# A change to a kernel

A Trainium2 kernel in raw Bass. Each change is traced through the code before it is run; then its result is given, and at the end why.

## The inputs

From the reference program:

~~~python
D_MODEL = 1024
BATCH = 1
SEQ = 512
DEPTH = 1
CTX_LEN = 256
GRID_W = 64
D_MIX = D_MODEL
RW_WIDTH = D_MIX // 2
RW_HEAD = 64
RW_HEADS = RW_WIDTH // RW_HEAD
DECAY_LORA = 64
AAA_LORA = 64
MLA_WIDTH = D_MIX - RW_WIDTH
MLA_HEADS = 8
QK_NOPE = 64
QK_ROPE = 32
QK_DIM = QK_NOPE + QK_ROPE
V_HEAD = MLA_WIDTH // MLA_HEADS
Q_LORA = 384
KV_LORA = 256
AXIS_DIM = QK_ROPE // 2
ROPE_THETA = 10000.0
Q_BLOCK = 128
NORM_EPS = 1e-6
LNX_EPS = 64e-5
ATTN_SCALE = QK_DIM ** -0.5
N_SHIFT = 3 * RW_WIDTH + 2 * DECAY_LORA + 2 * AAA_LORA
MLA_LAT = Q_LORA + KV_LORA + QK_ROPE
D_IN = N_SHIFT + RW_WIDTH + MLA_LAT + MLA_WIDTH
SPLITS = (N_SHIFT, N_SHIFT + RW_WIDTH, N_SHIFT + RW_WIDTH + MLA_LAT)
DEPTH_2 = 4
N_MIXERS = 3
HEAD_DIM = 64
MIX_WIDTH = D_MODEL
A_HEADS = 16
A_KV_HEADS = 4
A_GROUP = A_HEADS // A_KV_HEADS
A_IN = A_HEADS * HEAD_DIM + 2 * A_KV_HEADS * HEAD_DIM + MIX_WIDTH
B_HEADS = MIX_WIDTH // HEAD_DIM
WIN_H = 8
WIN_W = 16
C_HEADS = MIX_WIDTH // (2 * HEAD_DIM)
def setup_inputs(seed=0):
    out = dict(first_inputs(seed))
    for name, value in second_inputs(seed + 1).items():
        if name != "x":
            out[name + "_2"] = value
    return out
def setup_inputs(seed=0):
    import zlib
    import numpy as np
    out = dict(_drawn_inputs(seed))
    spreads = {}
    factors = {'ada_b': 3.98,
     'norm_g': 3.642,
     'rw_w2': 8.0,
     'rw_a0': 8.0,
     'rw_kk': 7.687,
     'rw_ka': 8.0,
     'rw_lnx_g': 8.0,
     'rw_lnx_b': 8.0,
     'mla_q_norm_g': 8.0,
     'mla_kv_norm_g': 8.0,
     'mla_w_uq': 4.961,
     'norm_g_2': 8.0,
     'ada_b_2': 7.901,
     'a_q_g_2': 8.0,
     'a_k_g_2': 8.0,
     'b_q_g_2': 8.0,
     'b_k_g_2': 8.0,
     'b_rpb_2': 8.0,
     'c_q_g_2': 8.0,
     'c_k_g_2': 8.0,
     'c_lam_q1_2': 64.0,
     'c_lam_k1_2': 64.0,
     'c_lam_q2_2': 7.788,
     'c_lam_k2_2': 22.007,
     'c_subln_g_2': 8.0}
    for name, (base, spread) in spreads.items():
        noise = np.random.default_rng([zlib.crc32(name.encode()), seed]).standard_normal(out[name].shape)
        drawn = base * np.exp(spread * noise) if base else spread * noise
        out[name] = jnp.asarray(drawn.astype(out[name].dtype))
    for name, factor in factors.items():
        out[name] = (out[name] * factor).astype(out[name].dtype)
    return out
~~~

## The kernel

This version passes the check below. Parts that the changes do not touch are left out, as marked.

~~~python
import math
from dataclasses import dataclass
from contextlib import ExitStack, contextmanager
import numpy as np
import concourse.bass as bass
from concourse import mybir
F32 = mybir.dt.float32
ALU = mybir.AluOpType
ACT = mybir.ActivationFunctionType
AX = mybir.AxisListType.X
P = 128
D = 1024
KT = D // P
SEQ, CTX = 512, 256
XT, CT = SEQ // P, CTX // P
NT = XT + CT
TOK = SEQ + CTX
GRID = 64
EPS = 1e-6
WCOLS = 512
# ... lines 21 to 23 left out
CH = 64
# ... lines 25 to 28 left out
Q_LORA, KV_LORA, QK_ROPE, QK_NOPE = 384, 256, 32, 64
# ... lines 30 to 62 left out
def shape_rope(axis):
# ... lines 64 to 66 left out
    row, col = (tok // GRID).astype(np.float32), (tok % GRID).astype(np.float32)
# ... lines 68 to 74 left out
    both = np.stack([c, s]).reshape(2, NT, P, 4 * n)
    return np.ascontiguousarray(both.transpose(2, 0, 1, 3))
def shape_window():
    col, key = np.arange(P) % QCOLS, np.arange(KCOLS)[None]
# ... lines 79 to 84 left out
def wide(ap, axis, n):
    a = ap.unsqueeze(axis)
    shape = list(a.shape)
    shape[axis] = n
    return a.broadcast_to(shape)
QCOLS, KCOLS, SPAN = 16, 32, 48
# ... lines 91 to 93 left out
class Counter:
    def __init__(self, sem):
        self.sem, self.base, self.count = sem, 0, 0
    def tick(self, n=1):
        self.count += n
        return self.sem, n
    def now(self):
        return self.sem, self.count
    def at(self, n):
        return self.sem, self.base + n
class Weights:
# ... lines 105 to 109 left out
        self.through = []
# ... lines 111 to 116 left out
    def send(self, sync, used=None):
        until = min((self.next if used is None else used) + self.SLOTS, len(self.chunks))
        while self.sent < until:
            n = self.sent
            src, rows, width = self.chunks[n]
            if n >= self.SLOTS:
                for semaphore, count in self.through[n - self.SLOTS]:
                    sync.wait_ge(semaphore, count)
# ... lines 125 to 127 left out
    def send_next(self, sync):
        src, rows, width = self.chunks[self.sent]
        for semaphore, count in self.through[self.sent - self.SLOTS]:
            sync.wait_ge(semaphore, count)
        dst = self.slots[self.sent % self.SLOTS][:, 0:rows * width].rearrange("p (k n) -> p k n", k=rows)
        sync.dma_start(dst, src).then_inc(self.loaded[self.sent % self.SLOTS].sem, 16)
        self.sent += 1
    def get(self, eng, again=None):
# ... lines 136 to 138 left out
        _, rows, width = self.chunks[n]
# ... lines 140 to 148 left out
        self.psum = self.stack.enter_context(nc.psum_tensor("psum", [P, 8 * 512], F32))
# ... lines 150 to 156 left out
    def bank(self, i, n=1):
        return self.psum[:, 512 * i:512 * (i + n)]
# ... lines 159 to 233 left out
    last = {}
# ... lines 235 to 243 left out
        last[v] = done
# ... lines 245 to 251 left out
def mod_operands(pr, dve, silu_w, pick, block, step, chunks=1):
# ... lines 253 to 259 left out
    at = 2 * (chunks - 1 - c)
# ... lines 261 to 266 left out
def mod_columns(pe, ps, rows, pick):
    n = pick.shape[1]
    for f in range(4):
        last = pe.matmul(ps[:, n * f:n * f + n], rows[:, P * f:P * f + P], pick[:, :], start=True, stop=True)
    return last
# ... lines 272 to 276 left out
def begin_stage(pr, out_t, bias_col, g_col):
# ... lines 278 to 282 left out
    with pr.stage() as (block, local):
        silu_w, pick = local("silu_wide", [P, KT, 32]), local("pick_rows", [P, 2])
# ... lines 285 to 293 left out
        def _(pe):
# ... lines 295 to 311 left out
            def columns(c):
                pe.wait_ge(*copied.at(c + 1))
                mod_columns(pe, sums(c), rows[:, c % 2, :], pick).then_inc(*turned.tick())
# ... lines 315 to 335 left out
        def _(act):
# ... lines 337 to 345 left out
            def move(i):
                act.wait_ge(*flipped.at(i + 1))
                act.activation(out_t[:, 4:KT, P * i:P * i + P],
                               pr.bank(2 * (i % 2) + 1).rearrange("p (f t) -> p f t", f=4), ACT.Copy).then_inc(*moved_a.tick())
            def copy_rows(c):
# ... lines 351 to 353 left out
                act.activation(rows[:, c % 2, :], pr.bank(4 + c % 2), ACT.Copy).then_inc(*copied.tick())
# ... lines 355 to 433 left out
def layer_in_stage(pr, layer, kind, ctx_out, q_t, k_t, v_s, z_s, follow=None):
# ... lines 435 to 442 left out
    units = []
# ... lines 444 to 468 left out
    with pr.stage() as (block, local):
# ... lines 470 to 473 left out
        at = 2 * WCOLS + (2 * NT * 64 if rope else 2 * 64)
# ... lines 475 to 492 left out
        def a_block(p, row, col):
            return pr.h_t[:, KH * col:KH * col + KH, P * (2 * p + row):P * (2 * p + row) + P]
# ... lines 495 to 605 left out
        def _(act):
            zs = 0
            def move(j):
# ... lines 609 to 620 left out
                act.activation(dst, src, ACT.Copy).then_inc(*moved.tick())
            def take_first(x):
# ... lines 623 to 625 left out
                act.activation(p1, part_of(2 * (plain + x), 0), ACT.Copy).then_inc(*p1_out.tick())
            def read_unit(i):
                nonlocal zs
                c, ck, part, t = units[i]
                wait_projected(act, i + 1)
                if ck in ("q", "k", "kv"):
# ... lines 632 to 636 left out
                    if ck == "kv":
                        act.activation(v_s[:, t, 0:256], ps(i)[:, 256:512], ACT.Copy)\
                            .then_inc(*v_copied.tick())
                elif ck == "v":
                    act.activation(v_dst(t, part), ps(i), ACT.Copy).then_inc(*v_copied.tick())
                else:
                    if zs >= 2:
                        act.wait_ge(*z_gated.at(zs - 1))
                    act.activation(z_s[:, t, WCOLS * part:WCOLS * part + WCOLS], ps(i)[:, :], ACT.Copy, scale=0.5)
                    act.activation(tanh_z[:, zs % 2, :], ps(i)[:, :], ACT.Tanh, scale=0.5).then_inc(*z_read.tick())
                    zs += 1
# ... lines 648 to 674 left out
        def _(pool):
# ... lines 676 to 712 left out
            def right_sums(c, piece):
                w = pr.weights.get(pool, w_next + c)
                ks = slice(2 * (piece // 4), 2 * (piece // 4) + 2)
                hs = slice(KH + 2 * (piece // 4), KH + 2 * (piece // 4) + 2)
# ... lines 717 to 761 left out
        def _(dve):
            steps = 0
            zs = 0
# ... lines 765 to 840 left out
            def gate_of(i):
                nonlocal zs
                c, ck, part, t = units[i]
                dve.wait_ge(*z_read.at(zs + 1))
                zv = z_s[:, t, WCOLS * part:WCOLS * part + WCOLS]
                dve.scalar_tensor_tensor(zv, tanh_z[:, zs % 2, :], 1.0, zv, ALU.add, ALU.mult)\
                    .then_inc(*z_gated.tick())
                zs += 1
# ... lines 849 to 932 left out
def pair_units(pairs):
    units, groups = [], []
    for pair in pairs:
        tiles, group = pair["tiles"], len(groups)
        if pair["joined"]:
            for x in range(2):
                units.append(dict(group=group, at=2 * P * x, joined=True, rows=64, tiles=tiles[2 * x:2 * x + 2]))
        else:
            for x, tile in enumerate(tiles):
                units.append(dict(group=group, at=P * x, joined=False, **tile))
        groups.append(dict(dst=pair["dst"], last=len(units) - 1, z=[t["z"] for t in tiles]))
    return units, groups
def pair_attention(pr, local, pairs, next_mod, spare=None, entry=None):
    (scored, maxed, exped, filled, taken_a, taken_v, summed, scaled, mixed, finished, operands) = (
        pr.counter(s) for s in (
            "at_scored", "at_maxed", "at_exped", "at_turned", "at_moved_a", "at_moved_v", "at_chained", "at_weighted",
            "at_mixed", "at_stored", "mod_operands"))
# ... lines 950 to 952 left out
    units, groups = pair_units(pairs)
    n, n_pairs = len(units), len(units) // 2
    by_rows = units[0]["rows"] == 64
    SIDE, OUT = pr.bank(6), pr.bank(7)
    rows_at = {(2 * c + 2 if n_pairs > 12 else c): c for c in range(6 if next_mod else 0)}
    columns_at = max(rows_at, default=-2) + 1
    gates_at = {g["last"] // 2: x for x, g in enumerate(groups)}
# ... lines 960 to 966 left out
    gate_t = local("gate_t", [P, SEQ])
# ... lines 968 to 970 left out
    if next_mod:
        mod_rows = local("mod_rows", [P, WCOLS])
        silu_w, pick = local("silu_wide", [P, KT, 42]), local("pick_rows", [P, 12])
# ... lines 974 to 983 left out
    def blocks_of(i):
        if joined(i):
            return [(m, CTX * t + P * kt) for m in range(2) for kt in range(2) for t in range(2)]
        kts = range(units[i]["keys"] // P)
        if i % 2:
            return [(m, P * kt) for m in (1, 0) for kt in kts]
        return [(m, P * kt) for kt in kts for m in range(2)]
# ... lines 991 to 1001 left out
    def tensor(pe, part):
# ... lines 1003 to 1005 left out
        def score(i, m, a, b):
            unit = units[i]
            if joined(i):
                tile = unit["tiles"][a // CTX]
                return pe.matmul(score_at(i, m)[:, a:b], tile["q"][m], tile["k"][m], start=True, stop=True)
            return pe.matmul(score_at(i, m)[:, a:b], unit["q"][m], unit["k"][m][:, a:b], start=True, stop=True)
        def score_pair(p):
            c, d = 2 * p, 2 * p + 1
            if joined(c):
                for i in (c, d):
                    if p:
                        wait_taken(p - 1, i - c if joined(2 * p - 1) else 2 * (i - c))
                    for a in range(0, SEQ, CTX):
                        for m in (1, 0):
                            last = score(i, m, a, a + CTX)
# ... lines 1021 to 1061 left out
        def side_free(p):
            before = [c for at, c in rows_at.items() if at < p]
            if before:
                pe.wait_ge(*rows_taken.at(max(before) + 1))
            if 0 <= columns_at < p:
                pe.wait_ge(*columns_out.at(1))
        def turn_pair(p):
            a, b = 2 * p, 2 * p + 1
            blocks = [prob[:, i % 2, m, at:at + P] for i in (a, b) for m, at in blocks_of(i)]
            zs = groups[gates_at[p]]["z"] if p in gates_at else []
            def wait_gates():
                pe.wait_ge(*scaled.at(b))
                if gates_at[p]:
                    pe.wait_ge(*finished.at(gates_at[p]))
                side_free(p)
            pe.wait_ge(*exped.at(2 * a + 2))
            low = [turn_bank(0, x // 8)[:, 64 * (x % 8):64 * (x % 8) + 64] for x in range(len(blocks))]
            high = [turn_bank(1, x // 8)[:, 64 * (x % 8):64 * (x % 8) + 64] for x in range(len(blocks))]
            low += [SIDE[:, 64 * x:64 * x + 64] for x in range(len(zs))]
            high += [OUT[:, 256 + 64 * x:256 + 64 * x + 64] for x in range(len(zs))]
            for x, block in enumerate(blocks + zs):
# ... lines 1083 to 1090 left out
                pe.transpose(low[x], block[0:64, :], pr.eye[0:64, 0:64])
                last = pe.transpose(high[x], block[64:128, :], pr.eye[64:128, 64:128])
                if x < len(blocks) and x % 8 == 7:
                    last.then_inc(*filled.tick())
            if zs:
                last.then_inc(*gates_turned.tick())
        def do_mix(i):
            unit = units[i]
            wait_taken(i // 2, steps(i // 2) - 1 if i % 2 else steps(i // 2) - 2)
            if unit["at"] == 0 and unit["group"]:
                pe.wait_ge(*finished.at(unit["group"]))
            if i % 2 == 0 and i // 2 in gates_at:
                pe.wait_ge(*gate_out.at(gates_at[i // 2] + 1))
            if joined(i):
                for kt in range(2):
                    for m in range(2):
                        x = turned_at(i, m, P * kt)
                        last = pe.matmul(OUT[64 * m:64 * m + 64, unit["at"]:unit["at"] + CTX], unit["tiles"][0]["v"][m][kt],
                                         prob_t[:, x:x + 2, :].rearrange("p x q -> p (x q)"), start=(kt == 0), stop=(kt == 1))
# ... lines 1110 to 1112 left out
            for kt in range(kts):
                for m in range(2):
                    last = pe.matmul(OUT[64 * m:64 * m + 64, unit["at"]:unit["at"] + P], unit["v"][m][kt],
                                     prob_t[:, turned_at(i, m, P * kt), :], start=(kt == 0), stop=(kt == kts - 1))
            last.then_inc(*mixed.tick())
        def wait_gates_out(p):
            done = [x for at, x in gates_at.items() if at <= p]
# ... lines 1120 to 1140 left out
        for p in range(n_pairs):
# ... lines 1142 to 1150 left out
            if p == columns_at:
                side_free(p)
                wait_gates_out(p)
                mod_columns(pe, SIDE[:, 0:48], mod_rows, pick).then_inc(*columns_done.tick())
    def scalar(act, part):
        def do_exp(i, m):
            act.wait_ge(*maxed.at(2 * i + 2 - m))
            if i >= 2:
                act.wait_ge(*filled.at(steps_before(i // 2 - 1) + steps(i // 2 - 1) - (0 if i % 2 else 1)))
            if joined(i):
                for t in range(2):
                    cols, x = slice(CTX * t, CTX * t + CTX), 2 * m + t
# ... lines 1163 to 1169 left out
        def take_step(p, e):
            act.wait_ge(*filled.at(steps_before(p) + e + 1))
# ... lines 1172 to 1174 left out
            act.activation(dst, src, ACT.Copy).then_inc(*taken_a.tick())
        def take_gate(group):
            if group:
                act.wait_ge(*finished.at(group))
            act.wait_ge(*gates_turned.at(group + 1))
            by_halves = gate_t[:, :].rearrange("p (x h q) -> p h x q", h=2, q=64)
            act.activation(by_halves[:, 0, :, :], SIDE[:, 0:256].rearrange("p (x q) -> p x q", q=64), ACT.Copy)
            act.activation(by_halves[:, 1, :, :], OUT[:, 256:512].rearrange("p (x q) -> p x q", q=64), ACT.Copy)\
# ... lines 1183 to 1190 left out
        for p in range(n_pairs):
            if 0 <= columns_at == p - 1:
                act.wait_ge(*columns_done.at(1))
                act.activation(pr.mod_sums[:, :, :].rearrange("p (c f) v -> p c f v", c=6),
                               SIDE[:, 0:48].rearrange("p (f c v) -> p c f v", c=6, v=2), ACT.Copy)\
# ... lines 1196 to 1204 left out
    def vector(dve, part, beside_second=None):
# ... lines 1206 to 1216 left out
        def do_inverse(i):
# ... lines 1218 to 1220 left out
            sums = slice(0, 4 if joined(i) else 2)
            dve.reciprocal(inv[:, i % 4, sums], total[:, i % 4, sums]).then_inc(*summed.tick())
        def take_step(p, e):
            dve.wait_ge(*filled.at(steps_before(p) + e + 1))
# ... lines 1225 to 1228 left out
        def finish(group):
            dve.wait_ge(*mixed.at(groups[group]["last"] + 1))
            dve.wait_ge(*gate_out.at(group + 1))
            dst = groups[group]["dst"]
            out, gate = OUT, gate_t[:, :]
            if units[groups[group]["last"]]["joined"]:
                out, gate = (x.rearrange("p (j q) -> p j q", j=2) for x in (out, gate))
            dve.tensor_tensor(dst, out, gate, ALU.mult).then_inc(*finished.tick())
# ... lines 1237 to 1242 left out
        for p in range(n_pairs):
# ... lines 1244 to 1256 left out
            if p == 0:
                if beside_second:
                    beside_second()
                if next_mod:
                    mod_operands(pr, dve, silu_w, pick, 1, operands, 6)
                do_inverse(0)
                do_inverse(1)
            if p in rows_at:
                c = rows_at[p]
                dve.wait_ge(*rows_done.at(c + 1))
                mod_take(dve, mod_rows[:, :], SIDE, c, rows_taken.at(max(c, 1))).then_inc(*rows_taken.tick())
        finish(len(groups) - 1)
# ... lines 1269 to 1312 left out
def window_pairs(q_t, k_t, v_s, v_mixed, z_s):
    pairs = []
    for j in range(8):
        rows = [slice(64 * m, 64 * m + 64) for m in range(2)]
        head = [slice(64 * (2 * j + m), 64 * (2 * j + m + 1)) for m in range(2)]
        tiles = [dict(window=None, keys=CTX, q=[q_t[s, j, P * t:P * t + P] for s in rows],
# ... lines 1319 to 1321 left out
        pairs.append(dict(pair=j, tiles=tiles, dst=q_t[:, j, SEQ:TOK], shape=lambda x: x))
    for j in range(8):
        rows = [slice(64 * m, 64 * m + 64) for m in range(2)]
        head = [slice(64 * (2 * j + m), 64 * (2 * j + m + 1)) for m in range(2)]
        tiles = []
        for t in range(XT):
# ... lines 1328 to 1338 left out
            tiles.append(dict(window=WINDOW_KIND[t], keys=2 * CTX, q=qs, k=ks, v=vs, z=z_s[:, t, P * j:P * j + P]))
        dst = q_t[:, j, 0:SEQ].rearrange("p (r t c) -> p t r c", t=XT, c=QCOLS)
        pairs.append(dict(pair=j, tiles=tiles, dst=dst,
                          shape=lambda x: x.rearrange("p (t r c) -> p t r c", t=XT, c=QCOLS)))
    return pairs
def window_attention(pr, local, entry, q_t, k_t, v_s, z_s):
    (scored, biased, maxed, exped, filled, emptied, summed, scaled, mixed, finished, operands) = (
        pr.counter(s) for s in (
            "at_scored", "at_weighted", "at_maxed", "at_exped", "at_turned", "at_moved_a", "at_chained",
            "at_combined", "at_mixed", "at_stored", "mod_operands"))
# ... lines 1349 to 1351 left out
    scratch = pr.h_t[:, :, :].rearrange("p k t -> p (k t)")
    v_mixed = scratch[:, 0:3 * D].rearrange("p (t n) -> p t n", t=3)
    prob_t = scratch[:, 3 * D:5 * D].rearrange("p (u h x q) -> p u h x q", u=2, h=2, x=8)
    pairs = window_pairs(q_t, k_t, v_s, v_mixed, z_s)
    units, groups = [], []
    for pair in pairs:
        for col, tile in enumerate(pair["tiles"]):
            units.append(dict(group=len(groups), pair=pair["pair"], col=col, last=col == len(pair["tiles"]) - 1, **tile))
        groups.append(dict(dst=pair["dst"], shape=pair["shape"], last=len(units) - 1, z=[t["z"] for t in pair["tiles"]]))
    n = len(units)
    first_x = min(i for i, u in enumerate(units) if u["window"] is not None)
    SPARE, OUT = pr.bank(6), pr.bank(7)
    rows_at = {4 + 2 * c: c for c in range(6)}
    mod_cols_at = max(rows_at)
    def kts(i):
        return units[i]["keys"] // P
    fills = {}
    for i in range(n + 1):
        if i < n:
            fills["probs", i] = len(fills) + 1
        if i and units[i - 1]["last"]:
            fills["gate", units[i - 1]["group"]] = len(fills) + 1
        if i == mod_cols_at:
            fills["mod_cols"] = len(fills) + 1
    def biased_by(i):
# ... lines 1377 to 1385 stand in the diff
    raw = entry.late[1][:, 0:16 * SPAN].rearrange("p (m r c) -> p m r c", m=2, r=8)
    window = local("window", [P, 3 * KCOLS + 2])
    neg_max = local("neg_max", [P, 4, 2])
    total = local("total", [P, 4, 2])
    inv = local("inv_total", [P, 4, 2])
    mod_rows = entry.late[0][:, WCOLS:2 * WCOLS]
    silu_w, pick = local("silu_wide", [P, KT, 42]), local("pick_rows", [P, 12])
    def table(x):
# ... lines 1394 to 1396 left out
    def beside(i, m):
        return pr.bank(2 * (i % 3) + m)[:, CTX:2 * CTX]
    def turned(i, half):
        return pr.bank(2 * (i % 3) + half)[:, 0:CTX * kts(i) // 2]
    def prob_of(i, m):
        return prob2[:, i % 2, :] if m else prob[:, i % 3, :]
    def tensor(pe, part):
        def wait_taken(i):
            pe.wait_ge(*emptied.at(fills["probs", i]))
        def do_score(i):
            if i >= 3:
                wait_taken(i - 3)
            sizes = [CTX] if i < first_x else [P, P, CTX]
# ... lines 1410 to 1421 left out
                    mod_row_sums(pe, beside(i, m), silu_w, w[:, :, 256 * m:256 * m + 256], rows_at[i], 6)\
                        .then_inc(*scored.tick())
                pr.weights.release(scored.at(2 * i + 2))
        def do_turn(i, group=None):
            zs = [] if group is None else groups[group]["z"]
            blocks = []
            if i < n:
                pe.wait_ge(*exped.at(2 * i + 2))
# ... lines 1430 to 1440 stand in the diff
                    last.then_inc(*low_turned.tick())
                if zs and blocks and x == len(low) - 1:
                    last.then_inc(*filled.tick())
                if not blocks:
                    continue
                if x == len(blocks):
                    pe.wait_ge(*low_turned.at(group + 1))
                last = pe.transpose(high[x][0], high[x][1][64:128, :], pr.eye[64:128, 64:128])
                if x == len(low) - 1:
                    last.then_inc(*filled.tick())
            if not blocks:
                pe.wait_ge(*low_turned.at(group + 1))
                for to, z in high:
                    last = pe.transpose(to, z[64:128, :], pr.eye[64:128, 64:128])
                last.then_inc(*filled.tick())
        def do_mix(i):
            group, col = units[i]["group"], units[i]["col"]
# ... lines 1458 to 1468 stand in the diff
            entry.scores(pe)
            do_score(0)
            do_score(1)
            return
        for i in range(n + 1):
            do_turn(i, units[i - 1]["group"] if i and units[i - 1]["last"] else None)
            if i == 0:
                entry.second_place(pe)
            if i + 2 < n:
                do_score(i + 2)
            if i == 1:
                entry.all_places(pe)
            if i >= 1:
# ... lines 1482 to 1489 stand in the diff
            old = i - 2 if m else i - 3
            if old >= 0:
                act.wait_ge(*filled.at(fills["probs", old]))
            act.activation(prob_of(i, m)[:, 0:units[i]["keys"]], score(i, m), ACT.Exp, bias=neg_max[:, i % 4, m:m + 1],
                           accum_out=total[:, i % 4, m:m + 1]).then_inc(*exped.tick())
        def take_turned(i):
            act.wait_ge(*filled.at(fills["probs", i]))
            if i >= 2:
                act.wait_ge(*mixed.at(i - 1))
            count = 2 * kts(i)
            both = pr.bank(2 * (i % 3), 2).rearrange("p (h x q) -> p h x q", h=2, q=64)
            dst, src = prob_t[:, i % 2, :, 0:count, :], both[:, :, 0:count, :]
            act.activation(dst, src, ACT.Copy).then_inc(*emptied.tick())
        def take_gate(group):
            act.wait_ge(*filled.at(fills["gate", group]))
            if group:
# ... lines 1506 to 1512 stand in the diff
                do_exp(i, 0)
                do_exp(i, 1)
            return
        if part == "between":
            take_turned(0)
            return
        for i in range(n + 1):
            if 1 <= i < n:
                take_turned(i)
            if 1 <= i and units[i - 1]["last"]:
                take_gate(units[i - 1]["group"])
# ... lines 1524 to 1530 stand in the diff
                do_exp(i + 2, 1)
    def vector(dve, part, beside_second=None):
        def do_max(i, m):
            dve.wait_ge(*scored.at(2 * i + m + 1))
            if i >= first_x:
                dve.wait_ge(*masked.at(2 * table_of(i) + m + 1))
                near = score(i, m)[:, 0:256]
                dve.tensor_tensor(near, near, table(table_of(i))[:, m, :], ALU.add).then_inc(*biased.tick())
                dve.wait_ge(*biased.at(biased_by(i) + m - 1))
            last = dve.tensor_reduce(neg_max[:, i % 4, m:m + 1], score(i, m), AX, ALU.max, negate=True)
            if i in rows_at:
                half = slice(256 * m, 256 * m + 256)
                last = mod_take(dve, mod_rows[:, half], beside(i, m), rows_at[i], maxed.at(2 * i - 2))
            last.then_inc(*maxed.tick())
        def do_inverse(i):
            dve.wait_ge(*exped.at(2 * i + 2))
            if i >= 4:
                dve.wait_ge(*scaled.at(i - 3))
            dve.reciprocal(inv[:, i % 4, :], total[:, i % 4, :]).then_inc(*summed.tick())
        def finish(group):
# ... lines 1551 to 1557 stand in the diff
            dve.tensor_scalar(v_mixed[:, x, cols], v_s[:, x, cols], late[:, 0:1], None, ALU.mult)\
                .then_inc(*picked.tick())
            dve.wait_ge(*picked.at(2 * x + at // WCOLS + 1))
            dve.scalar_tensor_tensor(v_mixed[:, x, cols], v_s[:, x + 1, cols], late[:, 1:2], v_mixed[:, x, cols],
                                     ALU.mult, ALU.add).then_inc(*blended.tick())
        if part == "first":
            for i in range(2):
                do_max(i, 0)
                do_max(i, 1)
            mod_operands(pr, dve, silu_w, pick, 1, operands, 6)
# ... lines 1568 to 1570 left out
        for i in range(n + 1):
# ... lines 1572 to 1580 left out
            if i >= 1 and units[i - 1]["last"]:
                finish(units[i - 1]["group"])
    def gpsimd(pool):
# ... lines 1584 to 1606 left out
        for i in range(n):
# ... lines 1608 to 1613 left out
            if i >= first_x and table_of(i) + 3 < 24 and units[i]["col"] != 2:
                mask_table(table_of(i) + 3)
    def sync(sp, part):
# ... lines 1617 to 1632 left out
        for i in range(n):
            if i >= first_x and units[i]["col"] == 0 and units[i]["pair"] < 7:
# ... lines 1635 to 1648 left out
def out_homes(local, tiles, z_s, k_t, v_s):
# ... lines 1650 to 1652 left out
    wide_keys = k_t.shape[1] == KT
# ... lines 1654 to 1663 left out
def out_sevens(pr, tiles, m_t, homes):
# ... lines 1665 to 1668 left out
    left = [left[:, place] for place in ((1, 0, 2) if len(tiles) == NT else (0, 1))]
# ... lines 1670 to 1681 left out
    def block(p, row, col):
        t = tiles[2 * p + 1 - row]
        return m_t[:, KH * col:KH * col + KH, P * t:P * t + P]
# ... lines 1685 to 1732 left out
    def take_first(act, x):
# ... lines 1734 to 1736 left out
        act.activation(p1, part(unit(x) + 1, 0), ACT.Copy).then_inc(*p1_out.tick())
# ... lines 1738 to 1757 left out
def layer_out_stage(pr, m_t, z_s, k_t, v_s):
# ... lines 1759 to 1762 left out
    with pr.stage() as (block, local):
        delta = local("delta", [P, 2, WCOLS])
        gate = local("gate", [P, D])
        sevens = out_sevens(pr, list(range(XT)), m_t, out_homes(local, range(XT), z_s, k_t, v_s))
        @block.tensor
        def _(pe):
            for f in range(KT):
                col = pr.modulation[:, 16 + f, 0:1]
                last = pe.transpose(pr.bank(0, 2)[:, P * f:P * f + P], col.broadcast_to([P, P]), pr.eye[:, :])
# ... lines 1772 to 1786 left out
        def _(act):
            act.wait_ge(*spread.at(1))
            act.activation(gate[:, :], pr.bank(0, 2), ACT.Copy).then_inc(*gates_copied.tick())
# ... lines 1790 to 1792 left out
        def _(dve):
            def gate_of(u):
                c, t = divmod(u, XT)
                cols = slice(WCOLS * c, WCOLS * c + WCOLS)
# ... lines 1797 to 1799 left out
                dve.tensor_tensor(delta[:, u % 2, :], pr.bank(4 + u % 4), gate[:, cols], ALU.mult).then_inc(*gated.tick())
# ... lines 1801 to 1821 left out
        def _(sync):
            pr.weights.send(sync)
            for u in range(2 * XT):
                c, t = divmod(u, XT)
                cols = slice(WCOLS * c, WCOLS * c + WCOLS)
# ... lines 1827 to 1832 left out
def out_norm_stage(pr, tiles, m_t, bias_col, g_col, next_bank, columns=False, ctx_2=False):
# ... lines 1834 to 1846 left out
    with pr.stage() as (block, local):
        delta = local("delta", [P, 2, WCOLS])
        gate = local("gate", [P, 2, D])
# ... lines 1850 to 1862 left out
        def _(pe):
# ... lines 1864 to 1874 left out
            for v in range(gates):
                for f in range(KT):
                    col = pr.modulation[:, 16 + f, v:v + 1]
                    last = pe.transpose(pr.bank(2 * v, 2)[:, P * f:P * f + P], col.broadcast_to([P, P]), pr.eye[:, :])
# ... lines 1879 to 1907 left out
        def _(act):
# ... lines 1909 to 1924 left out
            for v in range(gates):
                last = act.activation(gate[:, v, :], pr.bank(2 * v, 2), ACT.Copy)
# ... lines 1927 to 1946 left out
        def _(dve):
# ... lines 1948 to 1974 left out
            for c in range(2):
                for i, t in enumerate(tiles):
                    v = 0 if t < XT else 1
                    cols = slice(WCOLS * c, WCOLS * c + WCOLS)
# ... lines 1979 to 1981 left out
                    dve.tensor_tensor(delta[:, u % 2, :], pr.bank(4 + u % 4), gate[:, v, cols], ALU.mult)\
# ... lines 1983 to 1999 left out
        def _(pool):
# ... lines 2001 to 2005 left out
            def root_of(j):
                c = slice(j, j + 1)
# ... lines 2008 to 2014 left out
            for c in range(2):
                for i, t in enumerate(tiles):
                    cols = slice(WCOLS * c, WCOLS * c + WCOLS)
# ... lines 2018 to 2023 left out
                    if c == 1:
                        if ctx_2:
                            f = slice(i, i + 1)
# ... lines 2027 to 2057 left out
def late_turns(pr, tiles, o_s, z_s, m_t, head_norm, square):
# ... lines 2059 to 2076 left out
    def scalar_move(act, k):
        t = tiles[k]
        act.wait_ge(*turned.at(k + 1))
        act.activation(m_t[:, :, P * t:P * t + P], pr.bank(banks[k], 2).rearrange("p (f t) -> p f t", f=KT), ACT.Copy,
# ... lines 2081 to 2099 left out
def out_seven_stage(pr, tiles, m_t, z_s, k_t, v_s, bias_col, g_col, next_bank, columns=False, turns=None):
# ... lines 2101 to 2111 left out
    with pr.stage() as (block, local):
        delta = local("delta", [P, 2, WCOLS])
        gate = local("gate", [P, 2, D])
# ... lines 2115 to 2126 left out
        def _(pe):
# ... lines 2128 to 2138 left out
            for v in range(2):
                for f in range(KT):
                    col = pr.modulation[:, 16 + f, v:v + 1]
                    last = pe.transpose(pr.bank(2 * v, 2)[:, P * f:P * f + P], col.broadcast_to([P, P]), pr.eye[:, :])
# ... lines 2143 to 2177 left out
        def _(act):
# ... lines 2179 to 2197 left out
            for v in range(2):
                last = act.activation(gate[:, v, :], pr.bank(2 * v, 2), ACT.Copy)
# ... lines 2200 to 2214 left out
        def _(dve):
            def gate_of(u):
# ... lines 2217 to 2221 left out
                dve.tensor_tensor(delta[:, u % 2, :], pr.bank(4 + u % 4), gate[:, v, WCOLS * c:WCOLS * c + WCOLS],
# ... lines 2223 to 2284 left out
        def _(pool):
# ... lines 2286 to 2290 left out
            def add(u):
                c, i = divmod(u, n)
                cols = slice(WCOLS * c, WCOLS * c + WCOLS)
# ... lines 2294 to 2298 left out
            def root_of(j):
                c = slice(j, j + 1)
# ... lines 2301 to 2342 left out
def first_block(pr):
    a = pr.args
    with ExitStack() as st:
        def buf(name, shape):
            return st.enter_context(pr.nc.sbuf_tensor(name, shape, F32))
# ... lines 2348 to 2358 left out
        at = 2 * NC * CH + NC * HEAD + XC * HEAD
        lnx = kept[:, at:at + 2 * PAIRS * HEAD].rearrange("p (i q f) -> p i q f", i=2, q=PAIRS)
        with ExitStack() as inner:
            def ibuf(name, shape):
                return inner.enter_context(pr.nc.sbuf_tensor(name, shape, F32))
# ... lines 2364 to 2383 left out
def shift_stage(pr, us, gate_s, masks, lora_w, ones, lnx, b):
# ... lines 2385 to 2394 left out
    KH, HALF, CHALF = KT // 2, SEQ // 2, CTX // 2
# ... lines 2396 to 2403 left out
    def c_ps(q, r):
        return pr.bank(4 * (q % 2) + 2 + r)[:, 0:CTX]
# ... lines 2406 to 2410 left out
    def w_block(w, q, row, col):
        at = P * ((2 * q + row) % 4)
        return w[:, KH * col:KH * col + KH, at:at + P]
    def t_block(row, h):
        ks = slice(KH * row, KH * row + KH)
# ... lines 2416 to 2423 left out
    silu_w, pick, MOD = b["silu_w"], b["pick"], pr.bank(7)
# ... lines 2425 to 2436 left out
    with pr.stage() as (block, local):
# ... lines 2438 to 2479 left out
        def _(act):
            def gate(f):
# ... lines 2482 to 2486 left out
                act.activation(gate_s[:, g, :], gate_s[:, g, :], ACT.Copy, scale=0.5).then_inc(*tanhed.tick())
            act.wait_ge(*cleared.at(1))
            for r in range(2):
                act.wait_ge(*projected.at(r + 1))
                act.activation(padded[:, r, 1:1 + SEQ], x_ps(0, r), ACT.Copy).then_inc(*copied.tick())
# ... lines 2492 to 2540 left out
        def _(dve):
# ... lines 2542 to 2569 left out
            def gate(f):
# ... lines 2571 to 2681 left out
        at = 5 * big + small * i
        b[name] = work[:, at:at + small].rearrange("p (d c t) -> p d c t", d=2, c=XC)
    at = 0
# ... lines 2685 to 2694 left out
def rwkv_prepare_stage(pr, p, us, lora, ones, b, lnx, gate_s, mix_t, latent):
# ... lines 2696 to 2714 left out
    units = LATENTS[p]
    lat = [x for x, u in enumerate(units) if u[0] != "z"]
    width = {"q": Q_LORA, "kv": KV_LORA}
    columns = {"q": Q_LORA, "kv": KV_LORA + QK_ROPE, "z": RW}
    chunk_at = {"q": 1, "kv": 2, "z": 0 if p == 0 else 3}
    finished = [x for x, u in enumerate(units)
# ... lines 2721 to 2726 left out
    silu_w, pick = b["silu_w"], b["pick"]
# ... lines 2728 to 2740 left out
    with pr.stage() as (block, local):
# ... lines 2742 to 2746 left out
        def _(act):
# ... lines 2748 to 2768 left out
            def take(x):
# ... lines 2770 to 2772 left out
                if kind == "z":
                    act.activation(latent["z" if p else "z_early"][t], ps, ACT.Copy, scale=0.5).then_inc(*z_read.tick())
# ... lines 2775 to 2791 left out
                act.activation(rows[:, x % 2, 0:w], ps[:, 0:w], ACT.Copy, scale=root[:, x % 2, :]).then_inc(*normed.tick())
# ... lines 2793 to 2803 left out
            if p == 0:
                act.activation(gate_rows[:, 0, :], pr.bank(7), ACT.Copy).then_inc(*mod_copied.tick())
            exponentials(0)
            if p == 0:
                act.wait_ge(*mod_multiplied.at(1))
                act.activation(gate_rows[:, 1, :], pr.bank(1), ACT.Copy).then_inc(*mod_copied.tick())
# ... lines 2810 to 2836 left out
        def _(pe):
# ... lines 2838 to 2939 left out
            if p == 0:
                for c in range(2):
                    mod_columns(pe, gate_sums[:, 8 * c:8 * c + 8], gate_rows[:, c, :], pick).then_inc(*mod_turned.tick())
# ... lines 2943 to 3053 left out
def rwkv_core_stage(pr, p, masks, b):
    multiplied, turned, taken_v, taken_a, begun, identity, added_eye, levelled, begun_mirrored = (
        pr.counter(n) for n in ("mm_multiplied", "mm_turned", "mm_taken_v", "mm_taken_a", "iv_prepared", "mm_identity",
                                "mm_added_eye", "mm_levelled", "mm_mirrored"))
# ... lines 3058 to 3063 left out
    groups = [("b", 1, None), ("b", 0, 0), ("b", 0, 1), ("k", 1, None), ("k", 0, 0), ("k", 0, 1)]
# ... lines 3065 to 3085 left out
    orders = [order_of(0), order_of(1)]
    def nth(n, d):
        return 2 * n + d + 1
    with pr.stage() as (block, local):
# ... lines 3090 to 3111 left out
        W, S, Y, U = 0, 2, 4, 6
        X, B = 0, 2
        @block.tensor
        def _(pe):
# ... lines 3116 to 3146 left out
            def products(bank, lhs, rhs, i, half=None):
# ... lines 3148 to 3150 left out
                width = CH if half is None else CH // 2
# ... lines 3152 to 3349 left out
        def _(act):
            def take_n(g):
# ... lines 3352 to 3355 left out
                act.activation(out, pair_ps(g, 0), ACT.Copy).then_inc(*taken_a.tick())
# ... lines 3357 to 3369 left out
            for i, (li, m, bi) in enumerate(steps):
# ... lines 3371 to 3375 left out
                act.activation(x_s[:, d, a:e, :], step_ps(X + i % 2, e - a, CH), ACT.Copy).then_inc(*x_out.tick())
            for n in range(CC, NC):
                for d in range(2):
                    act.wait_ge(*y_done.at(nth(n - CC, d)))
                    act.activation(b["y"][:, d, orders[d][n], :], scan_ps(Y, d), ACT.Copy).then_inc(*y_out.tick())
# ... lines 3381 to 3432 left out
        pair_attention_stage(pr, pairs, next_mod=True, spare=kept)
# ... lines 3434 to 3443 left out
    units = [("q", t) for t in range(XT)] + [("kv", t) for t in range(NT)]
# ... lines 3445 to 3665 left out
    units = []
# ... lines 3667 to 3676 left out
def diff_attention(pr, local, entry, layer, units, o_s, z_s, m_t, head_norm):
    (scored, maxed, exped, filled, emptied, inverted, ratioed, combined, mixed, stored, operands) = (
        pr.counter(s) for s in (
            "at_scored", "at_maxed", "at_exped", "at_turned", "at_moved_a", "at_chained", "at_weighted", "at_combined",
            "at_mixed", "at_stored", "mod_operands"))
# ... lines 3682 to 3686 left out
    TURN, OUT = pr.bank(6), pr.bank(7)
    steps = range(-2, n + 1)
    mod_rows_at = {8 * c + 6: c for c in range(6)}
    mod_cols_at = max(mod_rows_at, default=-4) + 1
# ... lines 3691 to 3696 left out
    fills = {}
# ... lines 3698 to 3716 left out
    mod_rows, square = entry.tail[:, 2 * TOK:2 * TOK + WCOLS], entry.rows[:, 2 * TOK:2 * TOK + WCOLS]
    silu_w, pick = local("silu_wide", [P, KT, 42]), local("pick_rows", [P, 12])
# ... lines 3719 to 3735 left out
    def tensor(pe, part):
# ... lines 3737 to 3746 left out
        def do_turn(i, g):
# ... lines 3748 to 3750 left out
            if at > 1:
                pe.wait_ge(*emptied.at(at - 1))
# ... lines 3753 to 3755 left out
            last.then_inc(*filled.tick())
        def do_mix(i):
            if i:
                pe.wait_ge(*stored.at(i))
            for kt in range(kts(i)):
                if kt % 4 == 0:
                    pe.wait_ge(*emptied.at(fills["probs", i, kt // 4]))
# ... lines 3763 to 3780 left out
        for i in range(n + 1):
# ... lines 3782 to 3801 left out
            if i in mod_rows_at:
                w = pr.weights.get(pe)
                at = fills["mod_rows", mod_rows_at[i]]
                pe.wait_ge(*emptied.at(at - 1))
                pe.wait_ge(*operands.at(2))
                mod_row_sums(pe, TURN, silu_w, w, mod_rows_at[i], 6).then_inc(*filled.tick())
                pr.weights.release(filled.at(at))
            if i == mod_cols_at:
                pe.wait_ge(*emptied.at(fills["mod_cols"] - 1))
                mod_columns(pe, TURN[:, 0:48], mod_rows, pick).then_inc(*filled.tick())
    def scalar(act, part):
        def do_exp(i, m):
            keys = units[i]["keys"]
            act.wait_ge(*maxed.at(2 * i + m + 1))
            if m == 0 and i >= 3:
                act.wait_ge(*filled.at(fills["probs", i - 3, parts(i - 3) - 1]))
# ... lines 3818 to 3824 left out
        def take_turned(i, g):
            act.wait_ge(*filled.at(fills["probs", i, g]))
# ... lines 3827 to 3829 left out
            act.activation(prob_t[:, i % 2, a:b, :], TURN[:, 0:P * (b - a)].rearrange("p (x q) -> p x q", q=P),
                           ACT.Copy).then_inc(*emptied.tick())
        def take_out(i):
            act.wait_ge(*mixed.at(i + 1))
            act.activation(o_s[:, units[i]["tile"], P * units[i]["head"]:P * units[i]["head"] + P], out_ps(i),
                           ACT.Copy, scale=inv[:, i % 4, 0:1]).then_inc(*stored.tick())
# ... lines 3836 to 3843 left out
        for i in range(n + 1):
# ... lines 3845 to 3855 left out
            if i == mod_cols_at:
                act.wait_ge(*filled.at(fills["mod_cols"]))
                act.activation(pr.mod_sums[:, :, :].rearrange("p (c f) v -> p c f v", c=6),
                               TURN[:, 0:48].rearrange("p (f c v) -> p c f v", c=6, v=2), ACT.Copy)\
                    .then_inc(*emptied.tick())
# ... lines 3861 to 3863 left out
    def vector(dve, part, beside_second=None):
# ... lines 3865 to 3904 left out
        for i in range(n + 1):
# ... lines 3906 to 3916 left out
            if i in mod_rows_at:
                c = mod_rows_at[i]
                dve.wait_ge(*filled.at(fills["mod_rows", c]))
                mod_take(dve, mod_rows[:, :], TURN, c, emptied.at(fills["mod_rows", max(c - 1, 0)]))\
                    .then_inc(*emptied.tick())
# ... lines 3922 to 3993 left out
    pr = Program(nc, args, out)
    a = args
    pr.X = pr.keep("x_tiles", [P, NT, D])
    pr.h_t = pr.keep("h_t", [P, KT, TOK])
    pr.par = pr.keep("params", [P, NPARAM])
    pr.eye = pr.keep("eye", [P, P])
    pr.silu_c = pr.keep("silu_c", [P, 32])
    pr.mu_self = pr.keep("mu_self", [P, SHIFT_TILES])
    pr.half_w0a0 = pr.keep("half_w0a0", [P, 16])
    pr.one_ka = pr.keep("one_ka", [P, 4])
    pr.ones = pr.keep("ones_column", [P, 2])
    pr.mod_sums = pr.keep("mod_sums", [P, 24, 2])
    pr.modulation = pr.keep("modulation", [P, 24, 2])
    pr.norm_scale = pr.keep("norm_scale", [P, 8, 2])
    pr.lam = pr.keep("lam", [P, 8])
    pr.rpb_pad = nc.dram_tensor("rpb_pad", [16 * 15 * P], F32)
    pr.x_aside = nc.dram_tensor("x_aside", [P, NT * D], F32)
    pr.rpb_wide = nc.dram_tensor("rpb_wide", [16 * 15 * QCOLS * SPAN], F32)
    pr.weights = Weights(pr)
# ... lines 4013 to 4027 left out
    at = 3 * RW
    w, a = x[..., at:at + 128], x[..., at + 128:at + 256]
    both = np.concatenate([w[..., 0:64], a[..., 0:64], w[..., 64:128], a[..., 64:128]], -1)
# ... lines 4031 to 4063 left out
~~~

## The check

Each version is built for the chip and then run in the instruction-level simulator with its race detector on. The run must end, and the outputs must be finite and agree with the reference within bounds. A version can fail by a data race, a semaphore race, a deadlock, NaN or inf, wrong values, a read of memory that it has not written, or a refusal by the build. The simulator fills memory that was never written with NaN and refuses most reads of bytes that still belong to an earlier tile.

## Change 1, to the kernel above

~~~diff
--- before.py
+++ after.py
@@ -1377,9 +1377,21 @@
         return 2 * sum(u["window"] is not None for u in units[:i + 1])
     def table_of(i):
         return 3 * units[i]["pair"] + units[i]["window"]
-    spare_users = sorted(at for what, at in fills.items() if what[0] == "gate" or what == "mod_cols")
-    def before(at):
-        return emptied.at(max((x for x in spare_users if x < at), default=0))
+    def place(group):
+        if len(groups[group]["z"]) == XT:
+            return slice(0, SEQ)
+        return slice(CTX * (group % 2), CTX * (group % 2) + CTX)
+    def gate_before(group):
+        if group and place(group) == slice(0, SEQ):
+            return emptied.at(fills["gate", group - 1])
+        if group >= 2:
+            return emptied.at(fills["gate", group - 2])
+    def mixed_before(group):
+        if group and place(group) == slice(0, SEQ):
+            return finished.at(group)
+        if group >= 2:
+            return finished.at(group - 1)
+    mod_place = place(units[mod_cols_at - 1]["group"] + 1)
     final_unit = {table_of(i): i for i in range(first_x, n)}
     prob, prob2 = local("prob", [P, 3, 2 * CTX]), entry.free[:, 0:4 * CTX].rearrange("p (u k) -> p u k", u=2)
     gate_t = entry.late[0][:, 0:SEQ]
@@ -1430,11 +1442,15 @@
                 blocks = [prob_of(i, m)[:, P * kt:P * kt + P] for kt in range(kts(i)) for m in range(2)]
             if zs:
                 pe.wait_ge(*scaled.at(groups[group]["last"] + 1))
-                pe.wait_ge(*before(fills["gate", group]))
-            low = [(SPARE[:, 64 * x:64 * x + 64], z) for x, z in enumerate(zs)]
+                if group >= 2:
+                    pe.wait_ge(*gate_before(group))
+                if units[i - 1]["group"] == units[mod_cols_at - 1]["group"] + 1:
+                    pe.wait_ge(*emptied.at(fills["mod_cols"]))
+                gate = SPARE[:, place(group)]
+            low = [(gate[:, P * x:P * x + 64], z) for x, z in enumerate(zs)]
             low += [(turned(i, 0)[:, 64 * x:64 * x + 64], block) for x, block in enumerate(blocks)]
             high = [(turned(i, 1)[:, 64 * x:64 * x + 64], block) for x, block in enumerate(blocks)]
-            high += [(SPARE[:, CTX + 64 * x:CTX + 64 * x + 64], z) for x, z in enumerate(zs)]
+            high += [(gate[:, P * x + 64:P * x + P], z) for x, z in enumerate(zs)]
             for x in range(len(low)):
                 last = pe.transpose(low[x][0], low[x][1][0:64, :], pr.eye[0:64, 0:64])
                 if x == len(zs) - 1:
@@ -1457,12 +1473,13 @@
             group, col = units[i]["group"], units[i]["col"]
             if i == first_x:
                 pe.wait_ge(*blended.at(6))
-            if col == 0 and group:
-                pe.wait_ge(*finished.at(group))
+            if col == 0 and group >= 2:
+                pe.wait_ge(*mixed_before(group))
+            out = OUT[:, place(group)]
             wait_taken(i)
             for kt in range(kts(i)):
                 for m in range(2):
-                    last = pe.matmul(OUT[64 * m:64 * m + 64, P * col:P * col + P], units[i]["v"][m][kt],
+                    last = pe.matmul(out[64 * m:64 * m + 64, P * col:P * col + P], units[i]["v"][m][kt],
                                      prob_t[:, i % 2, :, 2 * kt + m, :], start=(kt == 0), stop=(kt == kts(i) - 1))
             last.then_inc(*mixed.tick())
         if part == "first":
@@ -1482,8 +1499,8 @@
                 do_mix(i - 1)
             if i == mod_cols_at:
                 pe.wait_ge(*maxed.at(2 * max(rows_at) + 2))
-                pe.wait_ge(*before(fills["mod_cols"]))
-                mod_columns(pe, SPARE[:, 0:48], mod_rows, pick).then_inc(*filled.tick())
+                pe.wait_ge(*emptied.at(fills["gate", units[i - 1]["group"] - 1]))
+                mod_columns(pe, SPARE[:, mod_place][:, 0:48], mod_rows, pick).then_inc(*filled.tick())
     def scalar(act, part):
         def do_exp(i, m):
             act.wait_ge(*maxed.at(2 * i + m + 1))
@@ -1502,12 +1519,9 @@
             act.activation(dst, src, ACT.Copy).then_inc(*emptied.tick())
         def take_gate(group):
             act.wait_ge(*filled.at(fills["gate", group]))
-            if group:
-                act.wait_ge(*finished.at(group))
-            count = len(groups[group]["z"])
-            act.activation(gate_t[:, 0:P * count].rearrange("p (x h q) -> p h x q", h=2, q=64),
-                           SPARE.rearrange("p (h x q) -> p h x q", h=2, q=64)[:, :, 0:count, :], ACT.Copy)\
-                .then_inc(*emptied.tick())
+            if group >= 2:
+                act.wait_ge(*mixed_before(group))
+            act.activation(gate_t[:, place(group)], SPARE[:, place(group)], ACT.Copy).then_inc(*emptied.tick())
         if part == "first":
             for i in range(2):
                 do_exp(i, 0)
@@ -1524,7 +1538,7 @@
             if i == mod_cols_at:
                 act.wait_ge(*filled.at(fills["mod_cols"]))
                 act.activation(pr.mod_sums[:, :, :].rearrange("p (c f) v -> p c f v", c=6),
-                               SPARE[:, 0:48].rearrange("p (f c v) -> p c f v", c=6, v=2), ACT.Copy)\
+                               SPARE[:, mod_place][:, 0:48].rearrange("p (f c v) -> p c f v", c=6, v=2), ACT.Copy)\
                     .then_inc(*emptied.tick())
             if i + 2 < n:
                 do_exp(i + 2, 0)
@@ -1550,8 +1564,8 @@
         def finish(group):
             dve.wait_ge(*mixed.at(groups[group]["last"] + 1))
             dve.wait_ge(*emptied.at(fills["gate", group]))
-            width, shape = P * len(groups[group]["z"]), groups[group]["shape"]
-            dve.tensor_tensor(groups[group]["dst"], shape(OUT[:, 0:width]), shape(gate_t[:, 0:width]), ALU.mult)\
+            shape = groups[group]["shape"]
+            dve.tensor_tensor(groups[group]["dst"], shape(OUT[:, place(group)]), shape(gate_t[:, place(group)]), ALU.mult)\
                 .then_inc(*finished.tick())
         def mix_values(x, at):
             cols, late = slice(at, at + WCOLS), window[:, 3 * KCOLS:3 * KCOLS + 2]
~~~

### Trace

1. The hunks, in order.
- Hunk 1 drops `spare_users`/`before`; adds `place`, `gate_before`, `mixed_before`, `mod_place`. Two-tile groups get half of the 512 columns of SPARE (PSUM bank 6), OUT (bank 7) and `gate_t`, by parity.
- Hunk 2 (`do_turn`): waits before the gate transposes; new columns `P*x` and `P*x+64`.
- Hunk 3 (`do_mix`): the wait on `finished` moves from `at(group)` to `mixed_before(group)`; writes `out = OUT[:, place(group)]`.
- Hunk 4: `mod_columns` waits on an older gate and writes `SPARE[:, mod_place][:, 0:48]`.
- Hunk 5 (`take_gate`): `mixed_before`, one flat copy.
- Hunk 6: the `mod_sums` copy reads the moved columns.
- Hunk 7 (`finish`): reads both operands at `place(group)`.

2. The numbers. Eight context pairs give groups 0 to 7 of two units (0 to 15); eight window pairs give groups 8 to 15 of four (16 to 47). So n = 48 and first_x = 16. `rows_at` has keys 4 to 14, hence `mod_cols_at` = 14. Unit 13 belongs to group 6, so `mod_place = place(7)` = 256:512. Even groups 0 to 6 use 0:256, odd ones 256:512, groups 8 to 15 use 0:512. At i = 14 the fills come as probs 14, gate 6, mod_cols, which is the order of the printed `take_turned`, `take_gate` and mod copy.

3. Is `gate` unbound when there are no `zs`? The comprehensions that name it then loop over an empty list and never evaluate it. `groups` and `units` exist before `mod_place` is computed. This is legal.

4. Does the new layout keep the values? Low halves go to columns 128x..128x+63 and high halves to 128x+64..128x+127. The removed ACT rearrangement put `x h q` order into `gate_t`; the flat copy now produces that same order. For group 8, x = 3 ends at 512. The mod copy reads 256:304, where `mod_columns` writes. Values and bounds hold.

5. Do the byte reuses hold? Gate 2 reuses 0:256 of SPARE and waits for gate 0; gate 3 waits for gate 1. Gate 8 needs both halves: it waits for gate 7, and ACT increments `emptied` in order, so gate 6 is out too. Gate 7 shares columns with mod_cols and waits for `fills["mod_cols"]`. mod_cols waits for gate 5, the last user of its half. OUT for group 2 waits for `finished.at(1)`, which is `finish(0)`; group 8 waits for `finished.at(8)`, all context groups. `gate_t` has the same waits on ACT. Bytes are never overwritten early.

6. Can a wait be circular? At i = 5 PE mixes unit 4 of group 2 after `finish(0)`, which needs mixed 2 and gate 0, both from earlier PE work. At i = 14 mod_cols needs gate 5, filled at i = 12, and maxed 30 of unit 14, scored at i = 12. At i = 16 gate 7 needs the mod copy from ACT's trip 14. Nothing looks forward.

7. Sharing banks 6 and 7 by halves raises another question: are accesses by two engines to one bank still ordered? The Trainium skill, PSUM page, says two engines on one bank and 32-partition quadrant collide even at disjoint columns, a TensorE write against a VectorE read included, and that software must guard by bank.

8. SPARE gates first. Can PE's group 1 transposes at i = 4 overlap ACT's `take_gate(0)`? `do_turn(4, 1)` first waits for `exped.at(10)`, the exponentials of unit 4, which ACT issues by `do_exp(i + 2, ...)` in trip 2, after `take_gate(0)` in that trip. ScalarE is strict FIFO on the skill's account, so this copy precedes exponential 4. Closed by `pe.wait_ge(*exped.at(2 * i + 2))`.

9. mod_cols next. At i = 14 PE has just transposed gate 6 into bank 6, columns 0:256. ACT reads it in `take_gate(6)`, trip 14. PE goes on to `do_score(16)`, which needs probs 13, then `do_mix(13)`, which needs probs 13, then maxed 30 and gate 5. Unit 14's maxima need no gate 6. No printed wait puts `take_gate(6)` before `mod_columns`, whose target is bank 6, columns 256:304, all partitions. The removed `before(fills["mod_cols"])` resolved to gate 6 and did order them. PE writing and ACT reading bank 6 are unordered.

10. OUT, first trips. PE at i = 2 runs `do_mix(1)`, giving mixed 2. DVE's `finish(0)`, in trip 2, waits for mixed 2 and gate 0, then reads bank 7, columns 0:256, over 128 partitions. PE at i = 3 runs `do_turn(3)` after exped 8, `do_score(5)` after probs 2, and `do_mix(2)` after probs 2. Group is 1, so `if col == 0 and group >= 2` adds no wait. `do_mix(2)` writes bank 7, columns 256:384.

11. Does another chain order `finish(0)` before that write? exped 8 is unit 3's, issued in ACT trip 1; it rests on unit 3's maxima, and `do_max(3)` needs scores made at PE i = 1. Probs 2 is emptied by `take_turned(2)`, which waits for mixed 1 and comes before `take_gate(0)` in ACT trip 2. `finish(0)` needs that later `take_gate(0)`. Hence every printed condition of `do_mix(2)` can be met before `finish(0)` starts. The DVE lines 1572 to 1580 are left out, but `finish` closes its trip, and nothing printed for PE waits for it. The removed `finished.at(group)` was the only visible guard.

12. A middle trip repeats it: `do_mix(4)` waits for `finished.at(1)` only, so `finish(1)` may still read bank 7 at 256:512 while PE writes 0:128. From group 8 on the wait is `finished.at(group)`, and the overlap ends with `do_mix(16)` after `finish(7)`.

13. Could disjoint columns be harmless to the check? The kernel's own `low_turned` wait separates low and high SPARE transposes that write disjoint columns, which fits a bank-level rule rather than a byte-level one.

14. Weighing: layout, counts, reuse of bytes and liveness all close. The earliest fault is bank 7, PE's mix of unit 2 against DVE's `finish(0)`; bank 6 at i = 14 comes later. Neither is ordered on the printed lines. The forecast is a race report for a PSUM bank conflict; the remaining doubt is whether disjoint halves count for the detector.

Verdict before the run: it fails with a data race (chance of passing: 17 in 100).

### Result

The version failed with a data race.

~~~text
PsumBankConflict: PSUM bank conflict (core 0): DVE READ(psum) and the earlier PE WRITE(psum) both use PSUM bank 7, partitions 0-31, and nothing orders them: the earlier instruction is PE instruction #9175 and engine DVE is only synchronized with PE instructions through #9162.
Prior Instruction I-17992 :  PE Matmult out=[dt.float32@psum_set+3840:[[4096, 64], [1, 128]]] in=[dt.float32@h_t_set+3200:[[6144, 128], [512, 2], [1, 64]], dt.float32@v_l1_set+5248:[[6144, 128], [1, 64]]] start_tensor_calc=False stop_tensor_calc=True tile_size=(128, 64) tile_position=(0, 0) 
Current Instruction I-21331 : DVE TensorTensor wait:S[at_moved_a]>=84 out=[dt.float32@q_l1_set+512:[[6144, 128], [1, 256]]] in=[dt.float32@psum_set+3584:[[4096, 128], [1, 256]], dt.float32@x_normed_16_set:[[2048, 128], [1, 256]]] op=AluOpType.mult  update:S[at_stored]++1
~~~

## Why change 1 failed

Another version passed the same check. Against the failing version (the hunks that bear on the fault; 3 others are left out):

~~~diff
--- before.py
+++ after.py
@@ -1377,21 +1376,14 @@
         return 2 * sum(u["window"] is not None for u in units[:i + 1])
     def table_of(i):
         return 3 * units[i]["pair"] + units[i]["window"]
-    def place(group):
-        if len(groups[group]["z"]) == XT:
-            return slice(0, SEQ)
-        return slice(CTX * (group % 2), CTX * (group % 2) + CTX)
-    def gate_before(group):
-        if group and place(group) == slice(0, SEQ):
-            return emptied.at(fills["gate", group - 1])
-        if group >= 2:
-            return emptied.at(fills["gate", group - 2])
-    def mixed_before(group):
-        if group and place(group) == slice(0, SEQ):
-            return finished.at(group)
-        if group >= 2:
-            return finished.at(group - 1)
-    mod_place = place(units[mod_cols_at - 1]["group"] + 1)
+    mod_group = units[mod_cols_at - 1]["group"]
+    def out_bank(group):
+        return pr.bank(7 - group % 2)
+    def gate_bank(group):
+        return pr.bank(6 + group % 2)
+    def copied_out(group):
+        at = fills["gate", group]
+        return emptied.at(fills["mod_cols"] if group == mod_group else at)
     final_unit = {table_of(i): i for i in range(first_x, n)}
     prob, prob2 = local("prob", [P, 3, 2 * CTX]), entry.free[:, 0:4 * CTX].rearrange("p (u k) -> p u k", u=2)
     gate_t = entry.late[0][:, 0:SEQ]
@@ -1442,15 +1434,13 @@
                 blocks = [prob_of(i, m)[:, P * kt:P * kt + P] for kt in range(kts(i)) for m in range(2)]
             if zs:
                 pe.wait_ge(*scaled.at(groups[group]["last"] + 1))
-                if group >= 2:
-                    pe.wait_ge(*gate_before(group))
-                if units[i - 1]["group"] == units[mod_cols_at - 1]["group"] + 1:
-                    pe.wait_ge(*emptied.at(fills["mod_cols"]))
-                gate = SPARE[:, place(group)]
-            low = [(gate[:, P * x:P * x + 64], z) for x, z in enumerate(zs)]
+                if group:
+                    pe.wait_ge(*finished.at(group))
+                gate = gate_bank(group)
+            low = [(gate[:, 64 * x:64 * x + 64], z) for x, z in enumerate(zs)]
             low += [(turned(i, 0)[:, 64 * x:64 * x + 64], block) for x, block in enumerate(blocks)]
             high = [(turned(i, 1)[:, 64 * x:64 * x + 64], block) for x, block in enumerate(blocks)]
-            high += [(gate[:, P * x + 64:P * x + P], z) for x, z in enumerate(zs)]
+            high += [(gate[:, CTX + 64 * x:CTX + 64 * x + 64], z) for x, z in enumerate(zs)]
             for x in range(len(low)):
                 last = pe.transpose(low[x][0], low[x][1][0:64, :], pr.eye[0:64, 0:64])
                 if x == len(zs) - 1:
@@ -1473,13 +1463,12 @@
             group, col = units[i]["group"], units[i]["col"]
             if i == first_x:
                 pe.wait_ge(*blended.at(6))
-            if col == 0 and group >= 2:
-                pe.wait_ge(*mixed_before(group))
-            out = OUT[:, place(group)]
+            if col == 0 and group:
+                pe.wait_ge(*copied_out(group - 1))
             wait_taken(i)
             for kt in range(kts(i)):
                 for m in range(2):
-                    last = pe.matmul(out[64 * m:64 * m + 64, P * col:P * col + P], units[i]["v"][m][kt],
+                    last = pe.matmul(out_bank(group)[64 * m:64 * m + 64, P * col:P * col + P], units[i]["v"][m][kt],
                                      prob_t[:, i % 2, :, 2 * kt + m, :], start=(kt == 0), stop=(kt == kts(i) - 1))
             last.then_inc(*mixed.tick())
         if part == "first":
@@ -1499,8 +1488,8 @@
                 do_mix(i - 1)
             if i == mod_cols_at:
                 pe.wait_ge(*maxed.at(2 * max(rows_at) + 2))
-                pe.wait_ge(*emptied.at(fills["gate", units[i - 1]["group"] - 1]))
-                mod_columns(pe, SPARE[:, mod_place][:, 0:48], mod_rows, pick).then_inc(*filled.tick())
+                pe.wait_ge(*emptied.at(fills["gate", mod_group]))
+                mod_columns(pe, gate_bank(mod_group)[:, 0:48], mod_rows, pick).then_inc(*filled.tick())
     def scalar(act, part):
         def do_exp(i, m):
             act.wait_ge(*maxed.at(2 * i + m + 1))
@@ -1564,8 +1556,8 @@
         def finish(group):
             dve.wait_ge(*mixed.at(groups[group]["last"] + 1))
             dve.wait_ge(*emptied.at(fills["gate", group]))
-            shape = groups[group]["shape"]
-            dve.tensor_tensor(groups[group]["dst"], shape(OUT[:, place(group)]), shape(gate_t[:, place(group)]), ALU.mult)\
+            width, shape = P * len(groups[group]["z"]), groups[group]["shape"]
+            dve.tensor_tensor(groups[group]["dst"], shape(out_bank(group)[:, 0:width]), shape(gate_t[:, 0:width]), ALU.mult)\
                 .then_inc(*finished.tick())
         def mix_values(x, at):
             cols, late = slice(at, at + WCOLS), window[:, 3 * KCOLS:3 * KCOLS + 2]
~~~

The rule comes from the message and from the Trainium skill's PSUM page: two engines on one bank and 32-partition quadrant need an order, even at disjoint columns. `place` put groups 0 and 1 into two halves of bank 7, and `if col == 0 and group >= 2` removed group 1's wait on `finished`.

The DVE instruction reads 3584 (7·512), 256 wide, into `q_l1_set+512`: this is `finish(0)`. The PE write at 3840 is 128 wide, columns 256:384. Its input at 3200 = 3072+128 means u=0, x=2, so kt=1, m=0, and v at 5248 = 5·1024+128 is pair 1. That is unit 2, group 1. `finish(0)` waits for mixed 2 and gate 0 (fill 4). Nothing makes `do_mix(2)` wait for `finish(0)`, so DVE is ordered only through #9162 while the write is #9175.

In the original kernel `finished.at(group)` ordered them. The repair cures it: `out_bank(group)` sends group 1 to bank 6, `copied_out(group - 1)` waits for the gate's copy out of that bank, and a gate's transposes wait for `finished.at(group)` before reusing the bank `finish` read.

A chip would be harmed if the accesses coincide: the skill measured a hardware error and mostly wrong read data for such overlaps. Not run on a chip.

The trace in hindsight. Steps 10 and 11 decided the case: `do_mix(2)` writes columns 256:384 of bank 7 with no wait on `finish(0)`, and the message names exactly that pair. Step 11 leaned on DVE lines left out of the listing, as it said; the message now shows no synchronization reached that far. Step 13's doubt, whether disjoint columns count, is settled for the checker. The second fault, in step 9 (`mod_columns` against `take_gate(6)` in bank 6), was not reported by this run. The passing version lacks it, because it waits on `emptied.at(fills["gate", mod_group])`, which is gate 6.

To carry over. When a change splits one PSUM bank into column halves to drop a wait between engines, check order per bank and quadrant: a TensorE write into one half still collides with a VectorE or ScalarE access to the other.
